# Gated feed-forwards around mLSTM and grouped attention, with prompt and sample tokens

A Trainium2 kernel in raw Bass, and a series of changes to it. Each change is traced through the code, then its result is given.

The kernel streams 99 weight slabs: the sync queue loads each into `raw`, the pool splits it into `whi` and `wlo` in slot s % 3, and the tensor engine multiplies it against activations split the same way, three products per term. `slab_free` and `slab_ready` pass the slots between pool and tensor engine; the pool writes slab s once `slab_free` reaches s + 1. The slabs serve in turn a feed-forward (33), one gate slab, five `S_V` slabs, twenty `S_F` slabs, three `S_UP` slabs used together, four `S_OUT` slabs and a second feed-forward (33). The slabs' products alternate over PSUM banks 0 to 3 for paired gate/up units, guarded by `pair_free`, and banks 4 to 7 for accumulations, guarded by `acc_free`. The scalar and vector engines empty the banks, and every hand-over, including those between instructions of the vector engine itself, goes through a counting semaphore.

## The inputs

The reference program's inputs, by name, type and shape:

~~~text
x_prompt: float32 [1, 1024, 1024]
x_sample: float32 [8, 8, 1024]
state_mlstm_C: float32 [1, 8, 4, 128, 128]
state_mlstm_n: float32 [1, 8, 4, 128]
state_mlstm_m: float32 [1, 8, 4]
cache_win128_kv: float32 [1, 8, 128, 2, 4, 64]
cache_win512_kv: float32 [1, 8, 512, 2, 4, 64]
cache_win2048_kv: float32 [1, 8, 1024, 2, 4, 64]
g_ffn1: float32 [1, 1024]
w1_gate: float32 [1, 1024, 2816]
w1_up: float32 [1, 1024, 2816]
w1_down: float32 [1, 2816, 1024]
g_mix: float32 [1, 1024]
w_in: float32 [1, 1024, 6408]
b_igate: float32 [1, 4]
b_fgate: float32 [1, 4]
g_mhead: float32 [1, 512]
w_up_m: float32 [1, 512, 1024]
w_up_a: float32 [1, 256, 1024]
w_out: float32 [1, 1024, 1024]
g_ffn2: float32 [1, 1024]
w2_gate: float32 [1, 1024, 2816]
w2_up: float32 [1, 1024, 2816]
w2_down: float32 [1, 2816, 1024]
g_final: float32 [1024]
~~~

## The kernel

This version passes the check below. Parts that the changes do not touch are left out, as marked.

~~~python
from contextlib import ExitStack
import numpy as np
import concourse.bass as bass
from concourse import mybir
F32 = mybir.dt.float32
F32R = mybir.dt.float32r
BF16 = mybir.dt.bfloat16
ALU = mybir.AluOpType
ACT = mybir.ActivationFunctionType
AX = mybir.AxisListType
P = 128
D = 1024
KT = D // P
SEQ, NB, T = 1024, 8, 8
SAMP = NB * T
TOK = SEQ + SAMP
F = 2816
FFN_ITERS = F // (2 * P)
CHUNKS = ((0, 384), (384, 384), (768, TOK - 768))
NC = len(CHUNKS)
H = 4
DK = 128
HD = 64
G = 3
NBLK = SEQ // P
EPS = 1e-6
NEG = -1e30
SLAB = 2048
S_IF = 3 * FFN_ITERS
S_V = S_IF + 1
S_F = S_V + 5
S_UP = S_F + 20
S_OUT = S_UP + 3
S_FFN2 = S_OUT + 4
SLABS = S_FFN2 + 3 * FFN_ITERS
PU_F = 6 * FFN_ITERS
PU_UP = PU_F + 20 * NC
PU_FFN2 = PU_UP + KT * NC
AU_IF = 24 * FFN_ITERS
AU_V = AU_IF + NC
AU_OUT = AU_V + 5 * 9
AU_FFN2 = AU_OUT + KT * NC
AU_END = AU_FFN2 + 24 * FFN_ITERS
C_ONES, C_ID, C_G, C_GM, C_EPS, C_ONE, C_BI, C_BF, C_MS, C_N = 0, 128, 256, 288, 292, 293, 294, 295, 296, 297
M_CAUSAL, M_SAMPLE, M_BLOCK, M_N = 0, 128, 192, 200
A_BAND, A_PAIR, A_ID, A_SAMP, A_N = 0, 256, 384, 512, 512 + 1176
KEYS_S = 128 + 512 + 512 + 24
SC_OFF = (0, 512, 1024)
def attention_units():
    out = []
    for g, blocks in ((0, NBLK), (1, NBLK), (2, NBLK)):
        for blk in range(blocks):
            first = (blk == 0, blk % 2 == 0, True)[g]
            out += [(g, blk, 0, 4, 1)] if first else [(g, blk, 0, 2, 2), (g, blk, 2, 2, 2)]
    return out
UNITS = attention_units()
ATT_IN = (16 * 5, 16 * 8, 16 * (5 + 5))
def program(nc, stream, xT, cols, masks, amasks, cos_t, sin_t, state_in, m_in, kc_in, vc_in,
            y_out, c_out, m_out, cs_out, ms_out, kr_out, va_out):
    dram = lambda name, shape: nc.dram_tensor(name, shape, F32).ap()
# ... lines 61 to 70 left out
    with ctx:
        at = [16512]
        def place(name, shape, dt=F32, offset=None):
            size = int(np.prod(shape[1:])) * (2 if dt == BF16 else 4)
            size = -(-size // 32) * 32
            o = at[0] if offset is None else offset
            t = nc.alloc_sbuf_tensor_at(name, shape, dt, offset=o)
            if offset is None:
                at[0] += size
            return t
        def overlay(base):
            o = [base]
            def put(name, shape, dt=F32):
                t = place(name, shape, dt, o[0])
                o[0] += -(-int(np.prod(shape[1:])) * (2 if dt == BF16 else 4) // 32) * 32
                assert o[0] <= 229344, (name, o[0])
                return t
            return put
# ... lines 89 to 94 left out
        MIX = at[0]
        h_hi = place("h_hi", [P, KT, TOK], F32R)
        h_lo = place("h_lo", [P, KT, TOK], F32R)
        ACTS = at[0]
        act_hi = place("act_hi", [P, 2, TOK], F32R)
        act_lo = place("act_lo", [P, 2, TOK], F32R)
        TEMP = at[0]
# ... lines 102 to 190 left out
        ps = nc.alloc_psum_tensor("ps", [P, 8, 512], F32)
        bank = lambda b, w: ps[:, b, 0:w]
        sem = lambda name: ctx.enter_context(nc.semaphore(name))
        acc_free = sem("acc_free")
        acc_full = sem("acc_full")
        acthi_done = sem("acthi_done")
        amb_ready = sem("amb_ready")
# ... lines 198 to 212 left out
        gM_ready = sem("gM_ready")
        gate_full = sem("gate_full")
        gates_in = sem("gates_in")
        ge_ready = sem("ge_ready")
# ... lines 217 to 232 left out
        mg_hid = sem("mg_hid")
        mg_ready = sem("mg_ready")
        mix_const = sem("mix_const")
        mrow_ready = sem("mrow_ready")
# ... lines 237 to 266 left out
        silu_done = sem("silu_done")
        slab_free = sem("slab_free")
        slab_ready = sem("slab_ready")
        smx_ready = sem("smx_ready")
# ... lines 271 to 287 left out
        ts_full = sem("ts_full")
        up_full = sem("up_full")
        v_staged = sem("v_staged")
        v_stored = [sem(f"v_stored{i}") for i in range(2)]
# ... lines 292 to 294 left out
        y_stored = [sem(f"y_stored{i}") for i in range(2)]
        ya_ready = sem("ya_ready")
        yt_full = sem("yt_full")
        block = ctx.enter_context(nc.Block())
        def ch(t, c):
            a, w = CHUNKS[c]
            return t[..., a:a + w]
        @block.sync
        def _(sp):
            def slab(s, j):
                sp.dma_start(raw[:, j, :], stream[s]).then_inc(raw_in[j], 16)
            def slab_behind(s, j):
                sp.wait_ge(slab_ready, s - 2)
                slab(s, j)
# ... lines 309 to 315 left out
            LOOPED = (S_UP + 3) // 3
# ... lines 317 to 319 left out
            for s in range(3 * LOOPED, S_UP + 6):
                slab_behind(s, s % 3)
            sp.wait_ge(up_full, PU_UP)
            sp.wait_ge(stored[0], 16 * 30)
            sp.wait_ge(stored[1], 16 * 30)
# ... lines 325 to 334 left out
            def load_head(h):
                s = h % 2
                for dst, src in ((qT[:, s], zqko[h]), (kT[:, s], zqko[4 + h]), (oT[:, s], zqko[8 + h]),
                                 (nM[:, s], rows[0, h].unsqueeze(0).to_broadcast([P, TOK])),
                                 (nm[:, s], rows[1, h].unsqueeze(0).to_broadcast([P, TOK])),
                                 (v1[:, s, 0:8], vm[0:SEQ, h].rearrange("(n p) e -> p n e", p=P)),
                                 (v1[0:SAMP, s, 8], vm[SEQ:TOK, h]), (Cs[:, s], state_in[h])):
                    sp.dma_start(dst, src).then_inc(head_in[s], 16)
# ... lines 343 to 446 left out
        def _(pool):
            pool.wait_ge(con_in, 16)
            with pool.Fori(0, SLABS // 3) as i:
                for j in range(3):
                    pool.wait_ge(raw_in[j], 16 * i + 16)
                    pool.wait_ge(slab_free, 3 * i + j + 1)
                    pool.tensor_tensor(whi[:, j, :], raw[:, j, :], con[:, C_ONES:C_ONES + 1].to_broadcast([P, SLAB]), ALU.mult).then_inc(hi_split, 1)
                    pool.wait_ge(hi_split, 3 * i + j + 1)
                    pool.tensor_tensor(wlo[:, j, :], raw[:, j, :], whi[:, j, :].bitcast(F32),
                                       ALU.subtract).then_inc(slab_ready, 1)
        @block.tensor
        def _(pe):
            ones = con[:, C_ONES:C_ONES + P]
            ident = con[:, C_ID:C_ID + P]
            def products(out, parts, nk):
                for k in range(nk):
                    w_hi, w_lo, x_hi, x_lo = parts(k)
                    pe.matmul(out, w_hi, x_hi, start=(k == 0), stop=False)
                    pe.matmul(out, w_hi, x_lo, start=False, stop=False)
                    last = pe.matmul(out, w_lo, x_hi, start=False, stop=(k == nk - 1))
                return last
            def norm(n, free):
                pe.wait_ge(acc_free, free)
                for c, (a, w) in enumerate(CHUNKS):
                    for k in range(KT):
                        q = 24 * n + 8 * c + k
                        pe.wait_ge(sq_ready, q + 1)
                        mm = pe.matmul(bank(4 + c, w), ones, sq[:, q % 2, 0:w], start=(k == 0), stop=(k == KT - 1))
                        mm.then_inc(sq_free, 1)
            def pair_unit(j, c, unit, par):
                a, w = CHUNKS[c]
                pe.wait_ge(pair_free, unit + 1)
                for half, full in ((0, gate_full), (1, up_full)):
                    products(bank(2 * par + half, w), lambda k: (
                        whi[:, j, (8 * half + k) * P:(8 * half + k + 1) * P],
                        wlo[:, j, (8 * half + k) * P:(8 * half + k + 1) * P],
                        h_hi[:, k, a:a + w], h_lo[:, k, a:a + w]), KT).then_inc(full, 1)
            def ffn(n):
                s0, pu, au = (0, 0, 0) if n == 0 else (S_FFN2, PU_FFN2, AU_FFN2)
                norm_n = 2 * n
                with pe.Fori(0, FFN_ITERS) as i:
                    for j in range(2):
                        pe.wait_ge(slab_ready, 3 * i + (s0 + j + 1))
                        for c in range(NC):
                            pe.wait_ge(h_ready, 24 * norm_n + 8 * (c + 1))
                            pair_unit(j, c, 6 * i + (pu + 3 * j + c), (3 * j + c) % 2)
                        pe.wait_ge(up_full, 6 * i + (pu + 3 * j + 3))
                        pe.sem_inc(slab_free, 1)
                    pe.wait_ge(slab_ready, 3 * i + (s0 + 3))
                    for c, (a, w) in enumerate(CHUNKS):
                        pe.wait_ge(pair_free, 6 * i + (pu + 3 + c + 1 + 2))
                        for d in range(KT):
                            v = 8 * c + d
                            pe.wait_ge(acc_free, 24 * i + (au + v + 1))
                            products(bank(4 + v % 4, w), lambda k: (
                                whi[:, 2, k * D + d * P:k * D + (d + 1) * P], wlo[:, 2, k * D + d * P:k * D + (d + 1) * P],
                                act_hi[:, k, a:a + w], act_lo[:, k, a:a + w]), 2).then_inc(acc_full, 1)
                    pe.wait_ge(acc_full, 24 * i + (au + 24))
                    pe.sem_inc(slab_free, 1)
            pe.wait_ge(con_in, 16)
            norm(0, 4)
            ffn(0)
            norm(1, 4 + AU_IF)
            pe.wait_ge(slab_ready, S_IF + 1)
            for c, (a, w) in enumerate(CHUNKS):
                pe.wait_ge(h_ready, 24 + 8 * (c + 1))
                pe.wait_ge(acc_free, AU_IF + c + 1)
                products(bank(4 + c, w), lambda k: (whi[:, 0, k * 256:k * 256 + P], wlo[:, 0, k * 256:k * 256 + P],
                                                    h_hi[:, k, a:a + w], h_lo[:, k, a:a + w]), KT).then_inc(acc_full, 1)
            pe.wait_ge(acc_full, AU_IF + 3)
            pe.sem_inc(slab_free, 1)
            for s in range(5):
                j = (S_V + s) % 3
                pe.wait_ge(slab_ready, S_V + s + 1)
                for t in range(9):
                    v = AU_V + 9 * s + t
                    a = min(t * P, TOK - P)
                    pe.wait_ge(acc_free, v + 1)
                    products(bank(4 + v % 4, 256), lambda k: (h_hi[:, k, a:a + P], h_lo[:, k, a:a + P],
                                                              whi[:, j, k * 256:(k + 1) * 256],
                                                              wlo[:, j, k * 256:(k + 1) * 256]), KT).then_inc(acc_full, 1)
                pe.wait_ge(acc_full, AU_V + 9 * s + 9)
                pe.sem_inc(slab_free, 1)
            with pe.Fori(0, 3) as i:
                for j in range(6):
                    pe.wait_ge(slab_ready, 6 * i + (S_F + j + 1))
                    for c in range(NC):
                        pair_unit(j % 3, c, 18 * i + (PU_F + 3 * j + c), (3 * j + c) % 2)
                    pe.wait_ge(up_full, 18 * i + (PU_F + 3 * j + 3))
                    pe.sem_inc(slab_free, 1)
            for j in range(2):
                pe.wait_ge(slab_ready, S_F + 18 + j + 1)
                for c in range(NC):
                    pair_unit(j, c, PU_F + 54 + 3 * j + c, (3 * j + c) % 2)
                pe.wait_ge(up_full, PU_F + 54 + 3 * j + 3)
                pe.sem_inc(slab_free, 1)
            def where(w):
                h, c = divmod(w, 9)
                return h, c, (SAMP if c == 8 else P), slice(c * P, c * P + (SAMP if c == 8 else P))
            def scores(w):
                h, c, n, tok = where(w)
                s = h % 2
                if c == 0:
                    pe.wait_ge(head_in[s], 128 * (h // 2 + 1))
                if w == 0:
                    pe.wait_ge(pair_free, PU_UP + 2)
                    pe.wait_ge(acc_free, 4 + AU_OUT)
                if w >= 2:
                    pe.wait_ge(kw_ready, w - 1)
                    pe.wait_ge(pm_ready, w - 1)
                pe.transpose(ps[0:n, 2 + w % 2, 0:P], kT[:, s, tok], ident)
                pe.matmul(ps[0:n, w % 2, 0:n], kT[:, s, tok], qT[:, s, tok], start=True, stop=True).then_inc(ts_full, 1)
            def outputs(w):
                h, c, n, tok = where(w)
                s = h % 2
                b = 4 + w % 2
                num, dn = ps[:, b, 0:n], ps[:, b, P:P + n]
                pe.wait_ge(pm_ready, w + 1)
                if w >= 2:
                    pe.wait_ge(hn_ready, w - 1)
                if c == 1:
# ... lines 568 to 586 left out
            def states(w):
# ... lines 588 to 590 left out
                if c < 8:
                    pe.wait_ge(cp_ready, 8 * h + c)
                    if c == 0 and h > 0:
                        pe.wait_ge(cs_ready, 8 * h)
                    pe.matmul(ps[:, 6, 0:DK + 1], kw[:, w % 2, :], v1[:, s, c, :], start=True, stop=True).then_inc(cu_full, 1)
# ... lines 596 to 604 left out
            def norm_head(h):
                pe.wait_ge(sqh_ready, h + 1)
                pe.wait_ge(cs_ready, 8 * h + 8)
                for c, (a, w) in enumerate(CHUNKS):
                    if 3 * h + c > 0:
                        pe.wait_ge(rs_read, 3 * h + c)
                    pe.matmul(bank(7, w), ones, ss[:, a:a + w], start=True, stop=True).then_inc(ss_full, 1)
            scores(0)
            for w in range(9 * H):
# ... lines 614 to 618 left out
                else:
                    outputs(w)
                    states(w)
                if w % 9 == 0 and w > 0:
                    norm_head(w // 9 - 1)
            norm_head(H - 1)
            def tokens(t, g, blk, n=1):
                if g == 0:
                    return t[:, blk * P:(blk + n) * P]
                if g == 1:
                    r, q = divmod(blk, 2)
                    return t.rearrange("p (n r) -> p r n", r=4)[:, r, q * P:(q + n) * P]
                return t.rearrange("p (i u) -> p u i", u=8)[:, blk, :]
# ... lines 632 to 650 left out
            def att_turn(u):
                pe.wait_ge(p_ready, u + 1)
                if u >= 2:
                    pe.wait_ge(pt_ready, u - 1)
                for i in range(4):
                    mm = pe.transpose(ps[:, 2 + u % 2, i * P:(i + 1) * P], ap_[:, u % 2, i * P:(i + 1) * P], ident)
                mm.then_inc(pt_full, 1)
# ... lines 658 to 669 left out
            NU = len(UNITS)
# ... lines 671 to 679 left out
            for n in range(NBLK):
                pe.wait_ge(ya_ready, n + 1)
                if n == 0:
                    pe.wait_ge(o_ready, NU)
# ... lines 684 to 725 left out
            def s_out_turn(b):
                pe.wait_ge(so_ready, b + 1)
                if b >= 1:
                    pe.wait_ge(soT_ready, b)
                pe.transpose(ps[0:HD, 7, 0:P], so[:, b % 2, 0:HD], ident).then_inc(sot_full, 1)
# ... lines 731 to 739 left out
            jm = [(S_UP + i) % 3 for i in range(3)]
            for c, (a, w) in enumerate(CHUNKS):
                pe.wait_ge(mx_ready, 6 * (c + 1))
                for d in range(KT):
                    unit = PU_UP + KT * c + d
                    par = d % 2
                    pe.wait_ge(pair_free, unit + 1)
                    for k0, nk, full, half in ((0, 4, gate_full, 0), (4, 2, up_full, 1)):
                        products(bank(2 * par + half, w), lambda k: (
                            whi[:, jm[(k0 + k) // 2], (k % 2) * D + d * P:(k % 2) * D + (d + 1) * P],
                            wlo[:, jm[(k0 + k) // 2], (k % 2) * D + d * P:(k % 2) * D + (d + 1) * P],
                            mx_hi[:, k0 + k, 0:w], mx_lo[:, k0 + k, 0:w]), nk).then_inc(full, 1)
            pe.wait_ge(up_full, PU_FFN2)
            pe.sem_inc(slab_free, 3)
            for s in range(4):
                j = (S_OUT + s) % 3
                pe.wait_ge(slab_ready, S_OUT + s + 1)
                for c, (a, w) in enumerate(CHUNKS):
                    pe.wait_ge(pair_free, PU_UP + KT * (c + 1) + 2)
                    for dd in range(2):
                        v = AU_OUT + 6 * s + 2 * c + dd
                        pe.wait_ge(acc_free, v + 1)
                        products(bank(4 + v % 4, w), lambda k: (
                            whi[:, j, k * 256 + dd * P:k * 256 + (dd + 1) * P], wlo[:, j, k * 256 + dd * P:k * 256 + (dd + 1) * P],
                            h_hi[:, k, a:a + w], h_lo[:, k, a:a + w]), KT).then_inc(acc_full, 1)
                pe.wait_ge(acc_full, AU_OUT + 6 * s + 6)
                pe.sem_inc(slab_free, 1)
            norm(2, 4 + AU_FFN2)
            ffn(1)
            norm(3, 4 + AU_END)
        @block.scalar
        def _(act):
            eps = con[:, C_EPS:C_EPS + 1]
            def norm(n, x_done):
                def squares(c):
                    a, w = CHUNKS[c]
                    x_done(c)
                    for k in range(KT):
                        q = 24 * n + 8 * c + k
                        if q >= 2:
                            act.wait_ge(sq_free, q - 1)
                        act.activation(sq[:, q % 2, 0:w], x[:, k, a:a + w], ACT.Square).then_inc(sq_ready, 1)
                    act.wait_ge(sq_free, 24 * n + 8 * (c + 1))
                    if c == 2:
                        act.wait_ge(*((ht_ready, 24 * n + 8) if n < 3 else (y_ready, 8)))
                    act.activation(rstd[:, c % 2, 0:w], bank(4 + c, w), ACT.Sqrt, bias=eps, scale=1.0 / D).then_inc(std_ready, 1)
                def highs(c):
                    a, w = CHUNKS[c]
                    for k in range(KT):
                        q = 24 * n + 8 * c + k
                        act.wait_ge(ht_ready, q + 1)
                        act.activation(h_hi[:, k, a:a + w], htmp[:, q % 2, 0:w], ACT.Copy).then_inc(hhi_ready, 1)
                squares(0)
                squares(1)
                if n < 3:
                    highs(0)
                squares(2)
                if n < 3:
                    highs(1)
                    highs(2)
            def ffn(n):
                pu, fu = (0, 0) if n == 0 else (PU_FFN2, 6 * FFN_ITERS)
                with act.Fori(0, FFN_ITERS) as i:
                    for j in range(2):
                        for c, (a, w) in enumerate(CHUNKS):
                            k = 3 * j + c
                            par = k % 2
                            act.wait_ge(gate_full, 6 * i + (pu + k + 1))
                            act.activation(silu[:, par, 0:w], bank(2 * par, w), ACT.Silu).then_inc(silu_done, 1)
                            act.wait_ge(mul_done, 6 * i + (fu + k + 1))
                            act.activation(act_hi[:, j, a:a + w], bank(2 * par + 1, w), ACT.Copy).then_inc(acthi_done, 1)
            def x0(c):
                act.wait_ge(x_in[c], 16)
            act.wait_ge(con_in, 16)
            norm(0, x0)
            ffn(0)
            norm(1, lambda c: act.wait_ge(acc_free, 4 + AU_IF - 16 + 8 * c))
            act.wait_ge(acc_free, 4 + AU_IF)
            act.dma_start(cost[:], cos_t).then_inc(tab_in, 16)
            act.dma_start(sint[:], sin_t).then_inc(tab_in, 16)
# ... lines 820 to 837 left out
            def store(u, dst):
                act.dma_start(dst, stage[:, u % 2, :, 0:dst.shape[-1]]).then_inc(stored[u % 2], 16)
            def plain(u, kind, pair, c):
                a, w = CHUNKS[c]
                par = u % 2
                if u >= 2:
                    act.wait_ge(stored[par], 16 * (u // 2))
                for half, full in ((0, gate_full), (1, up_full)):
                    act.wait_ge(full, PU_F + u + 1)
                    ins = act.activation(stage[:, par, half, 0:w], bank(2 * par + half, w),
                                         ACT.Sigmoid if kind == 2 else ACT.Copy, scale=DK ** -0.5 if kind == 1 else 1.0)
                ins.then_inc(pair_free, 1)
                act.wait_ge(pair_free, 2 + PU_F + u + 1)
                store(u, zqko[4 * kind + 2 * pair:4 * kind + 2 * pair + 2, :, a:a + w].rearrange("j p t -> p j t"))
            for j in range(3):
# ... lines 853 to 878 left out
            for j in range(6):
                for c, (a, w) in enumerate(CHUNKS):
                    u = 18 + 3 * j + c
                    act.wait_ge(rope_ready, 3 * j + c + 1)
                    act.sem_inc(pair_free, 1)
                    dst = (qr if j < 3 else kr_out)[j % 3]
                    store(u, dst[:, :, a:a + w].rearrange("s p t -> p s t"))
            with act.Fori(0, 4) as i:
                for j in range(2):
                    for c, (a, w) in enumerate(CHUNKS):
                        k = 3 * j + c
                        par = k % 2
                        act.wait_ge(stored[par], 48 * i + 16 * (18 + k // 2))
                        for half, full in ((0, gate_full), (1, up_full)):
                            act.wait_ge(full, 6 * i + (PU_F + 36 + k + 1))
                            ins = act.activation(stage[:, par, half, 0:w], bank(2 * par + half, w), ACT.Sigmoid)
                        ins.then_inc(pair_free, 1)
                        act.wait_ge(pair_free, 6 * i + (2 + PU_F + 36 + k + 1))
                        act.dma_start(zgate.rearrange("(i j s) p t -> i j p s t", j=2, s=2)[i, j, :, :, a:a + w],
                                      stage[:, par, :, 0:w]).then_inc(stored[par], 16)
# ... lines 899 to 920 left out
            def head_squares(h):
                act.wait_ge(hn_ready, 9 * (h + 1))
                if h > 0:
                    act.wait_ge(hm_out, 16 * h)
                act.activation(ss[:], hn[:, h % 2], ACT.Square).then_inc(sqh_ready, 1)
            def head_scale(h):
                for c, (a, w) in enumerate(CHUNKS):
                    act.wait_ge(ss_full, 3 * h + c + 1)
                    act.activation(ss[:, a:a + w], bank(7, w), ACT.Ln, bias=eps, scale=1.0 / DK).then_inc(rs_read, 1)
                act.wait_ge(rs_read, 3 * h + 3)
                act.activation(ss[:], ss[:], ACT.Exp, scale=-0.5).then_inc(rs_ready, 1)
            exps(0)
            for h in range(H):
                for c in range(9):
                    keys(9 * h + c)
                    if c == 1 and h > 0:
                        head_scale(h - 1)
                    if c == 7 and h + 1 < H:
                        exps(h + 1)
                head_squares(h)
# ... lines 941 to 960 left out
                act.activation(spx[:, b % 2, 664:1176], ps[:, 2, :], ACT.Exp, bias=m).then_inc(sp_ready, 1)
            for c, (a, w) in enumerate(CHUNKS):
                if c > 0:
                    act.wait_ge(up_full, PU_UP + KT * c)
                for k in range(6):
                    n = 6 * c + k
                    act.wait_ge(mx_in[n % 2], 16 * (n // 2 + 1))
                    act.activation(mx_hi[:, k, 0:w], mxin[:, n % 2, 0:w], ACT.Copy).then_inc(mx_hid, 1)
                for d in range(KT):
                    n = KT * c + d
                    act.wait_ge(mg_ready, n + 1)
                    act.activation(h_hi[:, d, a:a + w], bank(2 * (d % 2) + 1, w), ACT.Copy).then_inc(mg_hid, 1)
            norm(2, lambda c: act.wait_ge(acc_free, 4 + AU_OUT + 18 + 2 * (c + 1)))
            ffn(1)
            norm(3, lambda c: act.wait_ge(acc_free, 4 + AU_END - 16 + 8 * c))
            act.wait_ge(ms_stored, 16)
        @block.vector
        def _(dve):
            steps = [0]
            def link(ins):
                steps[0] += 1
                ins.then_inc(dve_step, 1)
                dve.wait_ge(dve_step, steps[0])
            dve.sem_inc(acc_free, 4)
            dve.sem_inc(pair_free, 2)
            dve.sem_inc(slab_free, 3)
            dve.wait_ge(con_in, 16)
            dve.tensor_copy(idb[:], con[:, C_ID:C_ID + P]).then_inc(idb_ready, 1)
            def norm(n, x_done):
                gains = con[:, C_G + 8 * n:C_G + 8 * n + 8]
                def scaled(c, k):
                    a, w = CHUNKS[c]
                    q = 24 * n + 8 * c + k
                    if k == 0:
                        x_done(c)
                        dve.wait_ge(std_ready, 3 * n + c + 1)
                        dve.reciprocal(rstd[:, c % 2, 0:w], rstd[:, c % 2, 0:w]).then_inc(rstd_ready, 1)
                        dve.wait_ge(rstd_ready, 3 * n + c + 1)
                    if n < 3:
                        if q >= 2:
                            dve.wait_ge(h_ready, q - 1)
                    elif q - 72 >= 2:
                        dve.wait_ge(y_stored[q % 2], 16 * ((q - 72) // 2))
                    ins = dve.scalar_tensor_tensor(htmp[:, q % 2, 0:w], x[:, k, a:a + w], gains[:, k:k + 1],
                                                   rstd[:, c % 2, 0:w], ALU.mult, ALU.mult)
                    ins.then_inc(ht_ready if n < 3 else y_ready, 1)
                def low(c, k):
                    a, w = CHUNKS[c]
                    q = 24 * n + 8 * c + k
                    dve.wait_ge(hhi_ready, q + 1)
                    dve.tensor_tensor(h_lo[:, k, a:a + w], htmp[:, q % 2, 0:w], h_hi[:, k, a:a + w].bitcast(F32),
                                      ALU.subtract).then_inc(h_ready, 1)
                order = [(c, k) for c in range(NC) for k in range(KT)]
                scaled(*order[0])
                for m, (c, k) in enumerate(order):
                    if m + 1 < len(order):
                        scaled(*order[m + 1])
                    if n < 3:
                        low(c, k)
            def ffn(n):
                pu, fu, au = (0, 0, 0) if n == 0 else (PU_FFN2, 6 * FFN_ITERS, AU_FFN2)
                with dve.Fori(0, FFN_ITERS) as i:
                    for j in range(2):
                        for c, (a, w) in enumerate(CHUNKS):
                            k = 3 * j + c
                            par = k % 2
                            up = bank(2 * par + 1, w)
                            dve.wait_ge(silu_done, 6 * i + (fu + k + 1))
                            dve.wait_ge(up_full, 6 * i + (pu + k + 1))
                            dve.tensor_tensor(up, silu[:, par, 0:w], up, ALU.mult).then_inc(mul_done, 1)
                            dve.wait_ge(acthi_done, 6 * i + (fu + k + 1))
                            dve.tensor_tensor(act_lo[:, j, a:a + w], up, act_hi[:, j, a:a + w].bitcast(F32),
                                              ALU.subtract).then_inc(pair_free, 1)
                    dve.wait_ge(acc_free, 24 * i + (au + 4))
                    for c, (a, w) in enumerate(CHUNKS):
                        for d in range(KT):
                            v = 8 * c + d
                            dve.wait_ge(acc_full, 24 * i + (au + v + 1))
                            dve.scalar_tensor_tensor(x[:, d, a:a + w], bank(4 + v % 4, w), 0.5, x[:, d, a:a + w],
                                                     ALU.mult, ALU.add).then_inc(acc_free, 1)
            norm(0, lambda c: dve.wait_ge(x_in[c], 16))
            ffn(0)
            norm(1, lambda c: dve.wait_ge(acc_free, 4 + AU_IF - 16 + 8 * c))
            for c, (a, w) in enumerate(CHUNKS):
                dve.wait_ge(acc_full, AU_IF + c + 1)
                dve.tensor_copy(zif_s[:, c, 0:w], ps[0:8, 4 + c, 0:w]).then_inc(if_staged, 1)
                dve.wait_ge(if_staged, c + 1)
                dve.sem_inc(acc_free, 1)
            dve.memset(svm[:], 1.0)
            link(dve.memset(sva[:], 1.0))
            for s in range(5):
                for t in range(9):
                    n = 9 * s + t
                    v = AU_V + n
                    r = slice(0, P) if t < 8 else slice(SAMP, P)
                    dve.wait_ge(acc_full, v + 1)
                    if n >= 2:
                        dve.wait_ge(v_stored[n % 2], 16 * (n // 2))
# ... lines 1059 to 1063 left out
                    dve.wait_ge(v_staged, n + 1)
                    dve.sem_inc(acc_free, 1)
            col = lambda c: con[0:32, c:c + 1]
            dve.wait_ge(gates_in, 16 * 16)
# ... lines 1068 to 1078 left out
            def scan(buf, op):
                for k in range(7):
                    for o, _, w, n in parts:
                        if k < n:
                            last = dve.tensor_tensor(buf[:, (k + 1) % 2, o:o + w], buf[:, k % 2, o:o + w],
                                                     buf[:, k % 2, o - 2 ** k:o - 2 ** k + w], op)
                    link(last)
# ... lines 1086 to 1095 left out
            for c in range(NBLK):
                link(dve.tensor_tensor(mtmp[:, c, :], mrow[:, :, c], lr[:, 1, :, c], ALU.max))
                ins = dve.tensor_tensor(mrow[:, :, c + 1], mtmp[:, c, :], lr[:, 0, :, c], ALU.add)
                link(ins)
            dve.sem_inc(mrow_ready, 1)
            dve.wait_ge(grow_io, 48 + 64)
            for (o, a, w, _), m in zip(parts, (mcol[:], col(C_MS))):
# ... lines 1103 to 1108 left out
            for j in range(6):
                for c, (a, w) in enumerate(CHUNKS):
# ... lines 1111 to 1113 left out
                    A, B = bank(2 * par, w), bank(2 * par + 1, w)
                    dve.wait_ge(stored[par], 16 * (u // 2))
                    dve.wait_ge(up_full, PU_F + u + 1)
                    o1, o2 = stage[:, par, 0, 0:w], stage[:, par, 1, 0:w]
                    stt = dve.scalar_tensor_tensor
# ... lines 1119 to 1143 left out
            def queries(h):
                s = h % 2
                dve.wait_ge(exp_ready, h + 1)
                dve.tensor_tensor(qw[:, s], qT[:, s], qw[:, s], ALU.mult).then_inc(qw_ready, 1)
# ... lines 1148 to 1167 left out
            def new_state(w):
# ... lines 1169 to 1173 left out
                if n > 0:
                    dve.wait_ge(cp_ready, n)
                if c == 1 and h > 0:
                    dve.wait_ge(cp_out, 16 * h)
                dst = Cp[:, (c + 1) % 2]
# ... lines 1179 to 1183 left out
            def sample_states(h):
                for b in range(NB):
                    n = 8 * h + b
                    dve.wait_ge(su_full, n + 1)
                    dve.scalar_tensor_tensor(Cs[:, h % 2, b], Cs[:, h % 2, b], ecol[:, h % 2, 1, b:b + 1],
                                             ps[:, 6 + b % 2, 0:DK + 1], ALU.mult, ALU.add).then_inc(cs_ready, 1)
# ... lines 1190 to 1201 left out
            def finish(h):
                dve.wait_ge(rs_ready, h + 1)
                link(dve.scalar_tensor_tensor(ss[:], hn[:, h % 2], con[:, C_GM + h:C_GM + h + 1], ss[:], ALU.mult, ALU.mult))
                dve.tensor_tensor(ss[:], ss[:], oT[:, h % 2], ALU.mult).then_inc(head_done, 1)
# ... lines 1206 to 1209 left out
            for w in range(9 * H):
# ... lines 1211 to 1215 left out
                hidden(w)
                if c == 1 and h > 0:
                    finish(h - 1)
                if c == 5 and h + 1 < H:
                    args(h + 1)
                if c == 7:
# ... lines 1222 to 1230 left out
            def att_max(u):
                nh = UNITS[u][3]
                dve.wait_ge(as_full, u + 1)
                if u >= 4:
                    dve.wait_ge(o_ready, u - 3)
                dve.tensor_reduce(amx[:, u % 4, 0:nh], ps[:, u % 2, :].rearrange("p (h k) -> p h k", h=nh), AX.X, ALU.max,
                                  negate=True).then_inc(mx_full, 1)
            def att_copy(u):
                dve.wait_ge(pt_full, u + 1)
                if u >= 2:
                    dve.wait_ge(ov_full, u - 1)
                dve.tensor_copy(apt[:, u % 2, :], ps[:, 2 + u % 2, :]).then_inc(pt_ready, 1)
            def att_out(u):
                nh = UNITS[u][3]
                dve.wait_ge(ov_full, u + 1)
                if u >= 2:
                    dve.wait_ge(o_stored[u % 2], 16 * (u // 2))
                dve.tensor_copy(ao[:, u % 2, 0:nh, 0:HD + 1], ps[:, 4 + u % 2, 0:nh * (HD + 1)].rearrange("p (h e) -> p h e", h=nh))
                dve.tensor_copy(ao[:, u % 2, 0:nh, HD + 1], amx[:, u % 4, 0:nh]).then_inc(o_ready, 1)
            NU = len(UNITS)
            att_max(0)
            att_max(1)
            att_copy(0)
            for u in range(NU):
                if u + 2 < NU:
                    att_max(u + 2)
                if u + 1 < NU:
                    att_copy(u + 1)
                att_out(u)
            for n in range(NBLK):
                s = n % 2
                dve.wait_ge(c_in[s], 16 * (n // 2 + 1))
                if n >= 2:
                    dve.wait_ge(ya_ready, n - 1)
                nmax = oc[:, s, :, :, HD + 1]
                link(dve.tensor_tensor(ocm[:, s], nmax[:, 0], nmax[:, 1], ALU.min))
                link(dve.tensor_tensor(ocm[:, s], ocm[:, s], nmax[:, 2], ALU.min))
                dve.tensor_tensor(ocw[:, s], ocm[:, s].unsqueeze(1).to_broadcast([P, G, H]), nmax,
                                  ALU.subtract).then_inc(ocw_ready, 1)
                dve.wait_ge(oce_ready, n + 1)
                for g in range(G):
                    last = dve.tensor_tensor(oc[:, s, g, :, 0:HD + 1], oc[:, s, g, :, 0:HD + 1],
                                             ocw[:, s, g, :].unsqueeze(2).to_broadcast([P, H, HD + 1]), ALU.mult)
                link(last)
                link(dve.tensor_tensor(oacc[:, s], oc[:, s, 0, :, 0:HD + 1], oc[:, s, 1, :, 0:HD + 1], ALU.add))
                dve.tensor_tensor(oacc[:, s], oacc[:, s], oc[:, s, 2, :, 0:HD + 1], ALU.add).then_inc(oc_read, 1)
                dve.wait_ge(oc_read, n + 1)
                link(dve.reciprocal(ocm[:, s], oacc[:, s, :, HD]))
                dve.tensor_tensor(yat[:, s].rearrange("p (h e) -> p h e", h=H), oacc[:, s, :, 0:HD],
                                  ocm[:, s].unsqueeze(2).to_broadcast([P, H, HD]), ALU.mult).then_inc(ya_ready, 1)
                dve.wait_ge(yt_full, n + 1)
                if n >= 2:
                    dve.wait_ge(c_out_[s], 16 * (n // 2))
                dve.tensor_copy(yT[:, s].rearrange("p j t -> p (j t)"), ps[:, n % 2, 0:256]).then_inc(yT_ready, 1)
            dve.wait_ge(s_const, 16 * (5 * G + 1))
            dve.tensor_copy(smb[:], spx[:, 1, :])
            for g in range(G):
                for h in range(H):
                    ins = dve.tensor_copy(sqr[:, g, h].rearrange("p b (r t) -> p b r t", t=T),
# ... lines 1290 to 1298 left out
                dve.tensor_reduce(smx[:, s, 3:4], smx[:, s, 0:3], AX.X, ALU.max, negate=True).then_inc(smx_ready, 1)
                if b > 0:
                    dve.wait_ge(sot_full, b)
                    dve.tensor_copy(soT[:, :, b - 1, :], ps[0:HD, 7, 0:P].rearrange("p (h r) -> p h r", h=H)[:, :, 0:T]).then_inc(soT_ready, 1)
                dve.wait_ge(st_full, b + 1)
                dve.tensor_copy(spt[:, 0:4, :], ps[:, 3, :].rearrange("p (i t) -> p i t", t=P))
                dve.tensor_copy(spt[:, 4:8, :], ps[:, 4, :].rearrange("p (i t) -> p i t", t=P))
                dve.tensor_copy(spt[:, 8, :], ps[:, 5, 0:P])
                dve.tensor_copy(spt[0:G * T, 9, :], ps[0:G * T, 5, P:2 * P]).then_inc(spt_ready, 1)
                dve.wait_ge(sv_full, b + 1)
                link(dve.reciprocal(smx[:, s, 0:1], ps[:, 6, HD:HD + 1]))
                dve.tensor_scalar(so[:, s, 0:HD], ps[:, 6, 0:HD], smx[:, s, 0:1], None, ALU.mult).then_inc(so_ready, 1)
            dve.wait_ge(sot_full, NB)
            dve.tensor_copy(soT[:, :, NB - 1, :], ps[0:HD, 7, 0:P].rearrange("p (h r) -> p h r", h=H)[:, :, 0:T]).then_inc(soT_ready, 1)
            for c, (a, w) in enumerate(CHUNKS):
                for k in range(6):
                    n = 6 * c + k
                    dve.wait_ge(mx_hid, n + 1)
                    dve.tensor_tensor(mx_lo[:, k, 0:w], mxin[:, n % 2, 0:w], mx_hi[:, k, 0:w].bitcast(F32),
                                      ALU.subtract).then_inc(mx_ready, 1)
                for d in range(KT):
                    n = KT * c + d
                    A, B = bank(2 * (d % 2), w), bank(2 * (d % 2) + 1, w)
                    dve.wait_ge(sg_in[n % 2], 16 * (n // 2 + 1))
                    dve.wait_ge(gate_full, PU_UP + n + 1)
                    if n > 0:
                        dve.wait_ge(mg_ready, n)
                    dve.tensor_tensor(mgt[:, 0:w], A, sgate[:, n % 2, 0, 0:w], ALU.mult)
                    dve.wait_ge(up_full, PU_UP + n + 1)
                    dve.tensor_tensor(B, B, sgate[:, n % 2, 1, 0:w], ALU.mult).then_inc(sg_read, 1)
                    dve.wait_ge(sg_read, n + 1)
                    dve.tensor_tensor(B, B, mgt[:, 0:w], ALU.add).then_inc(mg_ready, 1)
                    dve.wait_ge(mg_hid, n + 1)
                    dve.tensor_tensor(h_lo[:, d, a:a + w], B, h_hi[:, d, a:a + w].bitcast(F32),
                                      ALU.subtract).then_inc(pair_free, 1)
            for s in range(4):
                for c, (a, w) in enumerate(CHUNKS):
                    for dd in range(2):
                        v = AU_OUT + 6 * s + 2 * c + dd
                        d = 2 * s + dd
                        dve.wait_ge(acc_full, v + 1)
                        dve.tensor_tensor(x[:, d, a:a + w], bank(4 + v % 4, w), x[:, d, a:a + w], ALU.add).then_inc(acc_free, 1)
            norm(2, lambda c: dve.wait_ge(acc_free, 4 + AU_OUT + 18 + 2 * (c + 1)))
            ffn(1)
            norm(3, lambda c: dve.wait_ge(acc_free, 4 + AU_END - 16 + 8 * c))
def constants():
    ident = np.eye(P, dtype=np.float32)
    t = np.arange(P)
    masks = np.zeros((P, M_N), np.float32)
    masks[:, M_CAUSAL:M_CAUSAL + P] = np.where(t[:, None] <= t[None, :], 0.0, NEG)
    a = np.arange(SAMP)
    same = a[:, None] // T == a[None, :] // T
# ... lines 1351 to 1367 left out
    pos = np.concatenate([np.arange(SEQ), np.tile(SEQ + np.arange(T), NB)]).astype(np.float32)
    ang = np.tile((inv[:, None] * pos[None, :]).astype(np.float32), (4, 1)).astype(np.float64)
    return ident, masks, am, np.cos(ang).astype(np.float32), np.sin(ang).astype(np.float32)
def kernel(x_prompt, x_sample, state_mlstm_C, state_mlstm_n, state_mlstm_m,
# ... lines 1372 to 1376 left out
    A = np.asarray
# ... lines 1378 to 1384 left out
    def ffn(s0, wg, wu, wd):
        both = np.stack([tiles(wg[0]), tiles(wu[0])], 0).reshape(2, KT, P, FFN_ITERS, 2, P)
        v = stream[s0:s0 + 3 * FFN_ITERS].reshape(FFN_ITERS, 3, P, SLAB)
        v[:, 0:2] = both.transpose(3, 4, 2, 0, 1, 5).reshape(FFN_ITERS, 2, P, SLAB)
        v[:, 2] = tiles(wd[0]).reshape(FFN_ITERS, 2, P, D).transpose(0, 2, 1, 3).reshape(FFN_ITERS, P, SLAB)
# ... lines 1390 to 1439 left out
    args = [nc.dram_tensor(k, v.shape, F32, kind="ExternalInput").ap() for k, v in ins.items()]
    args += [nc.dram_tensor(k, s, F32, kind="ExternalOutput").ap() for k, s in outs.items()]
# ... lines 1442 to 1444 left out
    C = A(r["c_out"]).transpose(0, 2, 1)
# ... lines 1446 to 1456 left out
~~~

## The check

Each version is built for the chip and then run in the instruction-level simulator with its race detector on. The run must end, and the outputs must be finite and agree with the reference within bounds. A version can fail by a data race (a PSUM bank conflict among them), a semaphore race, a deadlock, NaN or inf, wrong values, a read of memory that it has not written, or a refusal by the build. The simulator fills memory that was never written with NaN and refuses most reads of bytes that still belong to an earlier tile.

## Change 1, to the kernel above

~~~diff
--- before.py
+++ after.py
@@ -473,6 +473,9 @@
                         pe.wait_ge(sq_ready, q + 1)
                         mm = pe.matmul(bank(4 + c, w), ones, sq[:, q % 2, 0:w], start=(k == 0), stop=(k == KT - 1))
                         mm.then_inc(sq_free, 1)
+            def release(full, count):
+                pe.wait_ge(full, count)
+                pe.sem_inc(slab_free, 1)
             def pair_unit(j, c, unit, par):
                 a, w = CHUNKS[c]
                 pe.wait_ge(pair_free, unit + 1)
@@ -490,8 +493,8 @@
                         for c in range(NC):
                             pe.wait_ge(h_ready, 24 * norm_n + 8 * (c + 1))
                             pair_unit(j, c, 6 * i + (pu + 3 * j + c), (3 * j + c) % 2)
-                        pe.wait_ge(up_full, 6 * i + (pu + 3 * j + 3))
-                        pe.sem_inc(slab_free, 1)
+                            if c == 0:
+                                release(gate_full, 6 * i + (pu + 3 * j + 1))
                     pe.wait_ge(slab_ready, 3 * i + (s0 + 3))
                     for c, (a, w) in enumerate(CHUNKS):
                         pe.wait_ge(pair_free, 6 * i + (pu + 3 + c + 1 + 2))
@@ -501,8 +504,8 @@
                             products(bank(4 + v % 4, w), lambda k: (
                                 whi[:, 2, k * D + d * P:k * D + (d + 1) * P], wlo[:, 2, k * D + d * P:k * D + (d + 1) * P],
                                 act_hi[:, k, a:a + w], act_lo[:, k, a:a + w]), 2).then_inc(acc_full, 1)
-                    pe.wait_ge(acc_full, 24 * i + (au + 24))
-                    pe.sem_inc(slab_free, 1)
+                        if c == 0:
+                            release(acc_full, 24 * i + (au + 1))
             pe.wait_ge(con_in, 16)
             norm(0, 4)
             ffn(0)
@@ -513,8 +516,7 @@
                 pe.wait_ge(acc_free, AU_IF + c + 1)
                 products(bank(4 + c, w), lambda k: (whi[:, 0, k * 256:k * 256 + P], wlo[:, 0, k * 256:k * 256 + P],
                                                     h_hi[:, k, a:a + w], h_lo[:, k, a:a + w]), KT).then_inc(acc_full, 1)
-            pe.wait_ge(acc_full, AU_IF + 3)
-            pe.sem_inc(slab_free, 1)
+            release(acc_full, AU_IF + 1)
             for s in range(5):
                 j = (S_V + s) % 3
                 pe.wait_ge(slab_ready, S_V + s + 1)
@@ -525,21 +527,22 @@
                     products(bank(4 + v % 4, 256), lambda k: (h_hi[:, k, a:a + P], h_lo[:, k, a:a + P],
                                                               whi[:, j, k * 256:(k + 1) * 256],
                                                               wlo[:, j, k * 256:(k + 1) * 256]), KT).then_inc(acc_full, 1)
-                pe.wait_ge(acc_full, AU_V + 9 * s + 9)
-                pe.sem_inc(slab_free, 1)
+                    if t == 2:
+                        release(acc_full, AU_V + 9 * s + 1)
             with pe.Fori(0, 3) as i:
                 for j in range(6):
                     pe.wait_ge(slab_ready, 6 * i + (S_F + j + 1))
                     for c in range(NC):
                         pair_unit(j % 3, c, 18 * i + (PU_F + 3 * j + c), (3 * j + c) % 2)
-                    pe.wait_ge(up_full, 18 * i + (PU_F + 3 * j + 3))
-                    pe.sem_inc(slab_free, 1)
+                        if c == 0:
+                            release(gate_full, 18 * i + (PU_F + 3 * j + 1))
             for j in range(2):
                 pe.wait_ge(slab_ready, S_F + 18 + j + 1)
                 for c in range(NC):
                     pair_unit(j, c, PU_F + 54 + 3 * j + c, (3 * j + c) % 2)
-                pe.wait_ge(up_full, PU_F + 54 + 3 * j + 3)
-                pe.sem_inc(slab_free, 1)
+                    if c == 0:
+                        release(gate_full, PU_F + 54 + 3 * j + 1)
+            release(up_full, PU_UP)
             def where(w):
                 h, c = divmod(w, 9)
                 return h, c, (SAMP if c == 8 else P), slice(c * P, c * P + (SAMP if c == 8 else P))
@@ -762,8 +765,8 @@
                         products(bank(4 + v % 4, w), lambda k: (
                             whi[:, j, k * 256 + dd * P:k * 256 + (dd + 1) * P], wlo[:, j, k * 256 + dd * P:k * 256 + (dd + 1) * P],
                             h_hi[:, k, a:a + w], h_lo[:, k, a:a + w]), KT).then_inc(acc_full, 1)
-                pe.wait_ge(acc_full, AU_OUT + 6 * s + 6)
-                pe.sem_inc(slab_free, 1)
+                    if s > 0 and c == 0:
+                        release(acc_full, AU_OUT + 6 * s + 1)
             norm(2, 4 + AU_FFN2)
             ffn(1)
             norm(3, 4 + AU_END)
@@ -983,7 +986,7 @@
                 dve.wait_ge(dve_step, steps[0])
             dve.sem_inc(acc_free, 4)
             dve.sem_inc(pair_free, 2)
-            dve.sem_inc(slab_free, 3)
+            dve.sem_inc(slab_free, 2)
             dve.wait_ge(con_in, 16)
             dve.tensor_copy(idb[:], con[:, C_ID:C_ID + P]).then_inc(idb_ready, 1)
             def norm(n, x_done):
~~~

The change moves most `slab_free` increments to an earlier unit of each slab, lowers the initial credit from 3 to 2, and adjusts the releases around the `S_UP` and `S_OUT` slabs. Two things are to be checked: whether every increment lets the pool overwrite only `whi`/`wlo` slots whose matmuls have finished, and whether the `slab_free` total reaches each value the pool awaits without a circular wait.

The pool writes slab s into slot s % 3, over slab s-3, when `slab_free` reaches s + 1. With credit 2 that takes s-1 releases, so slab s-2 has released. Its `release` waits for the end of a product of its own first unit, on `gate_full` or `acc_full`. The Trainium skill's page "TensorE: Matmul & The Clock Gate" says MATMULs complete in program order, so every matmul of slab s-3 has ended. Matmuls of slab s-2 still running read another slot.

The three slabs from `S_UP` = 59 are used together and need count 62. Slabs 0 to 58 give 2 + 59 = 61, and `release(up_full, PU_UP)` gives 62 after slab 58, whose slot 1 goes to slab 61. `pe.sem_inc(slab_free, 3)` makes 65. Slab 62 adds nothing because of `s > 0`; slabs 63 to 65 bring 66, 67 and 68, which is 2 + 66, so `ffn(1)` starts on the same rule. Elsewhere the tensor engine releases slab s-2 before it waits for slab s, so no circle closes. The pool's last count, 99, comes with slab 96's release.

Verdict: it passes the check.

Result: the version passed the check.

## Change 2, on top of change 1

~~~diff
--- before.py
+++ after.py
@@ -1263,8 +1263,6 @@
             for n in range(NBLK):
                 s = n % 2
                 dve.wait_ge(c_in[s], 16 * (n // 2 + 1))
-                if n >= 2:
-                    dve.wait_ge(ya_ready, n - 1)
                 nmax = oc[:, s, :, :, HD + 1]
                 link(dve.tensor_tensor(ocm[:, s], nmax[:, 0], nmax[:, 1], ALU.min))
                 link(dve.tensor_tensor(ocm[:, s], ocm[:, s], nmax[:, 2], ALU.min))
@@ -1324,8 +1322,6 @@
                     A, B = bank(2 * (d % 2), w), bank(2 * (d % 2) + 1, w)
                     dve.wait_ge(sg_in[n % 2], 16 * (n // 2 + 1))
                     dve.wait_ge(gate_full, PU_UP + n + 1)
-                    if n > 0:
-                        dve.wait_ge(mg_ready, n)
                     dve.tensor_tensor(mgt[:, 0:w], A, sgate[:, n % 2, 0, 0:w], ALU.mult)
                     dve.wait_ge(up_full, PU_UP + n + 1)
                     dve.tensor_tensor(B, B, sgate[:, n % 2, 1, 0:w], ALU.mult).then_inc(sg_read, 1)
~~~

The change removes the `ya_ready` wait ahead of the `ocm[:, s]` writes and the `mg_ready` wait ahead of the `mgt` write, leaving the slab releases as they are. Two things are to be checked: whether `mg_hid` or another wait orders the reads of `mgt` before its next write, and whether `yt_full` or another wait orders the reads of `ocm[:, s]` before its reuse.

`mgt` is written at the top of each merge unit and read by `dve.tensor_tensor(B, B, mgt[:, 0:w], ALU.add).then_inc(mg_ready, 1)`. Later in the same unit stands `dve.wait_ge(mg_hid, n + 1)`. The scalar engine's only `mg_hid` increments come from the copies into `h_hi` behind `act.wait_ge(mg_ready, n + 1)`, one per unit, 24 in all. Unit 0's wait for count 1 thus needs the add of unit 0, and unit 1 writes `mgt` after it. The same holds from unit 7 to unit 8, where the chunk changes, because n = 8c + d does not restart.

`ocm[:, s]` is last read in trip n-2 by the multiply into `yat[:, s]`. The `yt_full` wait follows it, but the vector engine's own count is enough. Trip n-1 runs five `link` calls on instructions queued behind that multiply, each followed by `dve.wait_ge(dve_step, steps[0])`. The queue is strict FIFO, so the first of those counts shows the multiply done. Trip n's first write of `ocm[:, s]` comes after all five. The slab releases of the version it starts from touch neither buffer.

Verdict: it passes the check.

Result: the version passed the check.

## Change 3, on top of change 1

~~~diff
--- before.py
+++ after.py
@@ -527,8 +527,8 @@
                     products(bank(4 + v % 4, 256), lambda k: (h_hi[:, k, a:a + P], h_lo[:, k, a:a + P],
                                                               whi[:, j, k * 256:(k + 1) * 256],
                                                               wlo[:, j, k * 256:(k + 1) * 256]), KT).then_inc(acc_full, 1)
-                    if t == 2:
-                        release(acc_full, AU_V + 9 * s + 1)
+                pe.wait_ge(acc_full, AU_V + 9 * s + 9)
+                pe.sem_inc(slab_free, 1)
             with pe.Fori(0, 3) as i:
                 for j in range(6):
                     pe.wait_ge(slab_ready, 6 * i + (S_F + j + 1))
~~~

The change moves the `slab_free` increment of the five `S_V` slabs from after tile `t == 2` to after all nine tiles, behind a wait on `acc_full`. Two things are to be checked: whether the pool still receives every `slab_free` count it needs for the tensor engine to progress with 2 initial credits, and whether each increment follows the last matmul on the `whi`/`wlo` slot it lets the pool overwrite.

The `S_V` slabs are 34 to 38, and each still adds exactly one to `slab_free`. The pool needs s + 1 for slab s, which with credit 2 means that slabs up to s-2 have released. The tensor engine runs all nine tiles of slab 34, waits for `acc_full` 267 + 9 = 276 from its own products, and releases; only then does it wait for slab 35. So slab 36, which needs count 37 = 2 + 35, is granted before slab 35 is begun. Slab 35 itself takes slab 33's release, made before this loop, and slab 40 takes slab 38's, made before slab 39 starts. No wait of the tensor engine stands in front of the increment that would satisfy it.

The count `AU_V + 9 * s + 9` is the ninth tile of the slab, whose last matmul is the slab's last, and matmuls complete in program order. Slab 34's increment admits slab 36 into slot 0, which held slab 33, whose matmuls all precede slab 34's. Slab 38's admits slab 40 into slot 1, which held slab 37. Each overwritten slot has had its last read.

Verdict: it passes the check.

Result: the version passed the check.

## Change 4, on top of change 1

~~~diff
--- before.py
+++ after.py
@@ -493,8 +493,8 @@
                         for c in range(NC):
                             pe.wait_ge(h_ready, 24 * norm_n + 8 * (c + 1))
                             pair_unit(j, c, 6 * i + (pu + 3 * j + c), (3 * j + c) % 2)
-                            if c == 0:
-                                release(gate_full, 6 * i + (pu + 3 * j + 1))
+                        pe.wait_ge(up_full, 6 * i + (pu + 3 * j + 3))
+                        pe.sem_inc(slab_free, 1)
                     pe.wait_ge(slab_ready, 3 * i + (s0 + 3))
                     for c, (a, w) in enumerate(CHUNKS):
                         pe.wait_ge(pair_free, 6 * i + (pu + 3 + c + 1 + 2))
@@ -504,8 +504,8 @@
                             products(bank(4 + v % 4, w), lambda k: (
                                 whi[:, 2, k * D + d * P:k * D + (d + 1) * P], wlo[:, 2, k * D + d * P:k * D + (d + 1) * P],
                                 act_hi[:, k, a:a + w], act_lo[:, k, a:a + w]), 2).then_inc(acc_full, 1)
-                        if c == 0:
-                            release(acc_full, 24 * i + (au + 1))
+                    pe.wait_ge(acc_full, 24 * i + (au + 24))
+                    pe.sem_inc(slab_free, 1)
             pe.wait_ge(con_in, 16)
             norm(0, 4)
             ffn(0)
~~~

The change puts the `slab_free` increments in the tensor engine's `ffn` back at the end of each slab, behind `up_full` and `acc_full` waits, while the other releases stay early. Two things are to be checked: whether `slab_free` still advances far enough for the pool under 2 initial credits, and whether the slabs at the boundaries between `ffn` and its neighbours keep each `whi`/`wlo` slot until its matmuls end.

In `ffn` each trip takes three slabs and again adds three to `slab_free`, now after `up_full` reaches `6 * i + (pu + 3 * j + 3)` and after `acc_full` reaches `24 * i + (au + 24)`. Both counts come from products already queued. The pool's first two slabs use the credits; slab 2 needs count 3, which slab 0's release supplies before the tensor engine turns to slab 1. In general slab s needs the release of slab s-2, made before slab s-1 is begun, so the pool is never asked for a slab that the tensor engine itself holds back.

At the first boundary, slab 34 needs 35 = 2 + 33, given by slab 32 once `acc_full` is 264. Slab 35 goes into slot 2 over slab 32 on slab 33's release at `AU_IF + 1`, a product behind all of slab 32. At the second, slab 66 needs 67 and slab 67 needs 68, from the first units of slabs 64 and 65; these prove slabs 63 and 64 finished, in slots 0 and 1. Slab 68 takes slot 2 after slab 66's release, with slab 65 done. Every slot is kept until its matmuls end.

Verdict: it passes the check.

Result: the version passed the check.

## Change 5, on top of change 1

~~~diff
--- before.py
+++ after.py
@@ -534,8 +534,8 @@
                     pe.wait_ge(slab_ready, 6 * i + (S_F + j + 1))
                     for c in range(NC):
                         pair_unit(j % 3, c, 18 * i + (PU_F + 3 * j + c), (3 * j + c) % 2)
-                        if c == 0:
-                            release(gate_full, 18 * i + (PU_F + 3 * j + 1))
+                    pe.wait_ge(up_full, 18 * i + (PU_F + 3 * j + 3))
+                    pe.sem_inc(slab_free, 1)
             for j in range(2):
                 pe.wait_ge(slab_ready, S_F + 18 + j + 1)
                 for c in range(NC):
~~~

The change moves the `slab_free` increment in the `pe.Fori(0, 3)` loop over the `S_F` slabs from after the first chunk to after the third, behind `up_full`. Two things are to be checked: whether the pool can supply each next slab to that loop with 2 initial credits, and whether the following two-slab loop and `release(up_full, PU_UP)` leave `slab_free` at the count the `S_UP` slabs require.

The `pe.Fori(0, 3)` loop covers slabs 39 to 56, and each still gives one increment, now when `up_full` reaches `18 * i + (PU_F + 3 * j + 3)`: 69 for slab 39, 120 for slab 56. Slab 41 needs count 42 = 2 + 40, which slab 39's release supplies before the tensor engine waits for slab 40. Slabs 39 and 40 are granted by the `S_V` slabs 37 and 38, already released. So the pool can always fill the next slab while one is in use, and the wait is on products already queued. Since a whole slab is finished at its release, the slot of the slab before it is free as well.

The two-slab loop takes slabs 57 and 58, granted at 58 and 59 by slabs 55 and 56. Their own releases at `gate_full` 121 and 124 bring 60 and 61, admitting slab 59 over slab 56 and slab 60 over slab 57; matmuls complete in program order, so both are finished. `release(up_full, PU_UP)` waits for 126, the end of slab 58, and brings 62, which slab 61 needs for slot 1. That is the full count for `S_UP` to `S_UP` + 2.

Verdict: it passes the check.

Result: the version passed the check.

## Change 6, on top of change 5

~~~diff
--- before.py
+++ after.py
@@ -504,8 +504,8 @@
                             products(bank(4 + v % 4, w), lambda k: (
                                 whi[:, 2, k * D + d * P:k * D + (d + 1) * P], wlo[:, 2, k * D + d * P:k * D + (d + 1) * P],
                                 act_hi[:, k, a:a + w], act_lo[:, k, a:a + w]), 2).then_inc(acc_full, 1)
-                        if c == 0:
-                            release(acc_full, 24 * i + (au + 1))
+                    pe.wait_ge(acc_full, 24 * i + (au + 24))
+                    pe.sem_inc(slab_free, 1)
             pe.wait_ge(con_in, 16)
             norm(0, 4)
             ffn(0)
@@ -534,8 +534,8 @@
                     pe.wait_ge(slab_ready, 6 * i + (S_F + j + 1))
                     for c in range(NC):
                         pair_unit(j % 3, c, 18 * i + (PU_F + 3 * j + c), (3 * j + c) % 2)
-                    pe.wait_ge(up_full, 18 * i + (PU_F + 3 * j + 3))
-                    pe.sem_inc(slab_free, 1)
+                        if c == 0:
+                            release(gate_full, 18 * i + (PU_F + 3 * j + 1))
             for j in range(2):
                 pe.wait_ge(slab_ready, S_F + 18 + j + 1)
                 for c in range(NC):
~~~

The change moves the down-projection release in `ffn` to after all chunks, behind the full `acc_full` count, and returns the `S_F` loop's release to after its first chunk, behind `gate_full`. Two things are to be checked: whether `slab_free` reaches the pool's awaited counts without a circular wait in `ffn`, and whether the `gate_full` wait proves the previous slab's matmuls finished before its `whi`/`wlo` slot is rewritten.

In `ffn` the third slab of a trip, 3i + 2, now adds its one to `slab_free` when `acc_full` reaches `24 * i + (au + 24)`, the last of its own 24 products. With credit 2 that increment is what slab 3i + 4 needs. The tensor engine makes it before it begins slab 3i + 3, and slab 3i + 3 was granted by slab 3i + 1 at its first unit. Products of the third slab wait for `acc_free`, which the vector engine raises with no `slab_free` wait in its path. No circle forms, and in the first `ffn` slab 32 releases at 264, ahead of slab 34's need for 35.

In the `S_F` loop the release waits for `18 * i + (PU_F + 3 * j + 1)`, so 67 for slab 39. That is the gate product of slab 39's first unit. Matmuls complete in program order, so all nine tiles of slab 38 have ended. The increment brings 42, and the pool writes slab 41 into slot 2, where slab 38 lay. The up product and chunks 1 and 2 of slab 39 still read slot 0, which the pool does not touch. The same step of one slab holds through slab 56.

Verdict: it passes the check.

Result: the version passed the check.
